# A change to a kernel

A Trainium2 kernel in raw Bass. Each change is traced through the code before it is run; then its result is given, and at the end why.

## The inputs

From the reference program:

~~~python
D_MODEL = 2048
BATCH = 1
SEQ = 256
DEPTH = 2
CHUNK = 64
Q_BLOCK = 128
D_DIFF = D_MODEL // 2
DIFF_HEAD_DIM = 128
DIFF_QK_HALF = DIFF_HEAD_DIM // 2
N_DIFF_HEADS = D_DIFF // DIFF_HEAD_DIM
DIFF_SCALE = 1.0 / math.sqrt(DIFF_QK_HALF)
D_POOL = D_MODEL // 4
POOL_WINDOWS = (2, 4, 8, 16)
N_POOL_GROUPS = len(POOL_WINDOWS)
POOL_GROUP = D_POOL // N_POOL_GROUPS
CONV_CH = D_MODEL // 4
CONV_K = 31
D_IN = 3 * D_DIFF + D_POOL + 2 * CONV_CH
D_MIX = D_DIFF + D_POOL + CONV_CH
D_FF = ((8 * D_MODEL // 3 + 127) // 128) * 128
FFN_CONV_K = 3
RMS_EPS = 1e-6
LN_EPS = 1e-5
kernel_name = "hybrid_diffattn_pool_conformer_convffn"
_drawn_inputs = setup_inputs
def setup_inputs(seed: int = 0) -> dict:
    key = jax.random.key(seed)
    ks = jax.random.split(key, 24)
    f32 = jnp.float32
    nrm = lambda k, shape, scale: jax.random.normal(k, shape, f32) * scale
    L = DEPTH
    return {
        "x": jax.random.normal(ks[0], (BATCH, SEQ, D_MODEL), f32),
        "norm_mix": 1.0 + nrm(ks[1], (L, D_MODEL), 0.05),
        "w_in": nrm(ks[2], (L, D_MODEL, D_IN), D_MODEL ** -0.5),
        "lam_q1": nrm(ks[3], (L, DIFF_QK_HALF), 0.1),
        "lam_k1": nrm(ks[4], (L, DIFF_QK_HALF), 0.1),
        "lam_q2": nrm(ks[5], (L, DIFF_QK_HALF), 0.1),
        "lam_k2": nrm(ks[6], (L, DIFF_QK_HALF), 0.1),
        "diff_head_gain": 1.0 + nrm(ks[7], (L, N_DIFF_HEADS, DIFF_HEAD_DIM), 0.05),
        "pool_w": nrm(ks[8], (L, N_POOL_GROUPS, POOL_GROUP, POOL_GROUP), POOL_GROUP ** -0.5),
        "pool_scale": 1.0 + nrm(ks[9], (L, D_POOL), 0.1),
        "conv_dw_w": nrm(ks[10], (L, CONV_K, CONV_CH), CONV_K ** -0.5),
        "conv_dw_b": nrm(ks[11], (L, CONV_CH), 0.02),
        "conv_ln_g": 1.0 + nrm(ks[12], (L, CONV_CH), 0.05),
        "conv_ln_b": nrm(ks[13], (L, CONV_CH), 0.02),
        "conv_pw_w": nrm(ks[14], (L, CONV_CH, CONV_CH), CONV_CH ** -0.5),
        "conv_pw_b": nrm(ks[15], (L, CONV_CH), 0.02),
        "w_out": nrm(ks[16], (L, D_MIX, D_MODEL), D_MIX ** -0.5),
        "norm_ffn": 1.0 + nrm(ks[17], (L, D_MODEL), 0.05),
        "w_ffn_in": nrm(ks[18], (L, D_MODEL, 2 * D_FF), D_MODEL ** -0.5),
        "ffn_conv_w": nrm(ks[19], (L, FFN_CONV_K, D_FF), FFN_CONV_K ** -0.5),
        "ffn_conv_b": nrm(ks[20], (L, D_FF), 0.02),
        "w_ffn_out": nrm(ks[21], (L, D_FF, D_MODEL), D_FF ** -0.5),
        "final_norm": 1.0 + nrm(ks[22], (D_MODEL,), 0.05),
    }
def setup_inputs(seed=0):
    import zlib
    import numpy as np
    out = dict(_drawn_inputs(seed))
    spreads = {}
    factors = {'conv_dw_b': 3.396, 'conv_ln_b': 7.193, 'conv_pw_b': 4.502, 'ffn_conv_b': 4.652}
    for name, (base, spread) in spreads.items():
        noise = np.random.default_rng([zlib.crc32(name.encode()), seed]).standard_normal(out[name].shape)
        drawn = base * np.exp(spread * noise) if base else spread * noise
        out[name] = __import__('jax').numpy.asarray(drawn.astype(out[name].dtype))
    for name, factor in factors.items():
        out[name] = (out[name] * factor).astype(out[name].dtype)
    return out
~~~

## The kernel

This version passes the check below. Parts that the changes do not touch are left out, as marked.

~~~python
import math
LAYERS = 2
DM = 2048
S = 256
P = 128
KC = DM // P
NH = 8
HALF = 64
CHUNK = 64
FF = 5504
FC = FF // P
POOL_WINDOWS = (2, 4, 8, 16)
CONV_K = 31
PAD = CONV_K - 1
NT = 4
RING = 4
PB = 8
PIECE = PB * P
# ... lines 19 to 23 left out
CJ = FC // NT
CR = FC - CJ * NT
DP = (FC + 1) // 2
# ... lines 27 to 29 left out
CT = C0 + CJ * 16
D0 = CT + 12
PIECES = D0 + 4 * DP
# ... lines 33 to 35 left out
TC = TB + 16
TT = TC + CJ * 8
TD = TT + 2 * NT
TILES = TD + 16
CREDIT = 8
DONE0, SLOT0 = 1, 1
LO0 = 1
# ... lines 43 to 59 left out
COLS = NT * P
# ... lines 61 to 64 left out
def group_ends():
    ends = [(g * 8 + 7, TA[g] + A_TILES[g] - 1) for g in range(9)]
    ends += [(B0 + 8 * g + 7, TB + 4 * g + 3) for g in range(4)]
    for j in range(CJ):
        ends += [(C0 + 16 * j + 7, TC + 8 * j + 3), (C0 + 16 * j + 15, TC + 8 * j + 7)]
# ... lines 70 to 75 stand in the diff
    return idx + 1 - sum(1 for e in ENDS if e <= idx)
def lam_init(l):
    return 0.8 - 0.6 * math.exp(-0.3 * l)
STEPS = {"dve": 235, "loop": 5, "pool": 5}
SEEN = {}
def program(nc, xT, wstream, params, lamv, consts, poolw, pww, gain_rows, outT):
    import concourse.bass as bass
    from concourse import mybir
    from contextlib import ExitStack
    f32, f32r = mybir.dt.float32, mybir.dt.float32r
    ALU, ACT, AX = mybir.AluOpType, mybir.ActivationFunctionType, mybir.AxisListType
    ctx = ExitStack()
    with ctx:
        def sb(name, shape, dt=f32, where=ctx):
# ... lines 90 to 104 stand in the diff
        whi = sb("whi", [P, RING, PIECE], f32r)
        wlo = sb("wlo", [P, RING, PIECE], f32r)
        con = sb("con", [P, NCON])
        par = sb("par", [P, NPAR + 1])
# ... lines 109 to 113 left out
        sq = sb("sq", [P, 2, S])
        half = sb("half", [P, NT, S])
        gt = sb("gt", [P, NT, S + 2])
# ... lines 117 to 136 left out
            ratio = sb("ratio", [P, NH, 2], f32, mixers)
            hs = sb("hs", [P, NH, 2], f32, mixers)
            hr = sb("hr", [P, NH, 2], f32, mixers)
        hidden0 = sb("hidden0", [P, FC, 2 * S], f32r, until_last_ffn)
# ... lines 141 to 146 stand in the diff
        MISC = ps[7][:, 0:S]
        PWISE = (ps[7][:, 0:S], ps[7][:, S:2 * S])
        POOLED = [ps[4][:, 0:S], ps[5][:, 0:S], MISC, ps[6][:, 0:S]]
        HEADS = POOLED
        PAIRS = (S0[:, 0:S], S0[:, S:2 * S])
        MAPS = [AT] * (NH - 1) + [S1]
# ... lines 153 to 156 left out
        raw_landed = [sem(f"raw_landed{s}") for s in range(RING)]
        hi_ready = sem("hi_ready")
        lo_ready = sem("lo_ready")
        slot_free = sem("slot_free")
        acc_done = sem("acc_done")
        evacuated = sem("evacuated")
# ... lines 163 to 223 left out
        hidden_ready = sem("hidden_ready")
        x_turned, x_copied = sem("x_turned"), sem("x_copied")
        gains_landed = sem("gains_landed")
        token_squared = sem("token_squared")
# ... lines 228 to 233 stand in the diff
        HALVES = 28 + 2 * FC
        HC = 28
        DVE_STEPS, DVE_LOOP = STEPS["dve"], STEPS["loop"]
        POOL_STEPS = STEPS["pool"]
        FFG = CJ + 1
        class Steps:
            def __init__(self, eng, s):
                self.eng, self.sem, self.base, self.n = eng, s, 0, 0
            def rebase(self, base):
                self.base, self.n = base, 0
            def step(self, ins):
                ins.then_inc(self.sem, 1)
# ... lines 246 to 251 stand in the diff
            sp.dma_start(raw[:, 0, 0:PIECE // 2], wstream[0, :, 0:PIECE // 2]).then_inc(half_landed, 16)
            sp.dma_start(raw[:, 0, PIECE // 2:], wstream[0, :, PIECE // 2:]).then_inc(raw_landed[0], 16)
            def load_x(part):
                c, n = X_PARTS[part]
                sp.dma_start(x[:, c:c + n, :], xT[:, c:c + n, :]).then_inc(x_loaded[part], 16)
            for s in range(1, RING):
                if s > 1:
                    load_x(s)
                sp.dma_start(raw[:, s, :], wstream[s, :, :]).then_inc(raw_landed[s], 16)
            for part in (4, 5):
                load_x(part)
            def load(r, s):
# ... lines 264 to 274 stand in the diff
                else:
                    sp.wait_ge(back_scaled, 2 - t)
                sp.dma_start(outT[:, t, c * COLS:c * COLS + COLS], xt[:, t, c * COLS:c * COLS + COLS]).then_inc(stored[q], 16)
            for q in range(len(STORES)):
                sp.wait_ge(stored[q], 16)
        @block.scalar
        def _(act):
            def gain_hi(c, gains):
                nc.scalar.activation(xg[:, c, 0:S], x[:, c, :], ACT.Copy,
                                     scale=par[:, gains + c:gains + c + 1]).then_inc(xhi_ready, 1)
            def high_half(s, a, b, done):
                nc.scalar.activation(whi[:, s, a:b], raw[:, s, a:b], ACT.Copy).then_inc(done, 1)
            act.dma_start(x[:, 0:2, :], xT[:, 0:2, :]).then_inc(x_loaded[0], 16)
            act.dma_start(par[:, P_NN:P_NN + KC], params[LAYERS][:, 0:KC]).then_inc(gain_loaded, 16)
            act.dma_start(x[:, 2:4, :], xT[:, 2:4, :]).then_inc(x_loaded[1], 16)
            act.wait_ge(evacuated, CREDIT)
# ... lines 291 to 297 left out
            act.wait_ge(raw_landed[0], 16)
# ... lines 299 to 305 left out
            for l in range(LAYERS):
                hidden = hidden_of[l]
                def hi(idx, rel, count=None):
# ... lines 309 to 311 left out
                    if isinstance(idx, int):
                        old = idx - RING
# ... lines 314 to 350 left out
                hooks = {}
                def at(idx, fn, *args):
                    hooks.setdefault(idx, []).append((fn, args))
                def run(a, b):
                    for idx in range(a, b):
                        hi(idx, idx)
                        for fn, args in hooks.get(idx, ()):
                            fn(*args)
# ... lines 359 to 420 left out
                def head_squares(h):
                    act.wait_ge(head_done, l * NH + h + 1)
                    nc.scalar.activation(qT[:, h, :], OUT, ACT.Copy).then_inc(head_copied, 1)
# ... lines 424 to 436 left out
                def pool_hi(*tiles):
                    for i in tiles:
                        act.wait_ge(pool_done, l * 4 + i + 1)
                        nc.scalar.activation(mix[:, 8 + i, 0:S], POOLED[i], ACT.Copy,
                                             scale=par[:, P_PS + i:P_PS + i + 1]).then_inc(phi_ready, 1)
                def copy_turned(u):
# ... lines 443 to 453 stand in the diff
                def gate_halves(j, tile, nt):
                    if isinstance(j, int) and j == 0:
                        act.wait_ge(evacuated, l * TILES + TC + CREDIT)
                    else:
                        act.wait_ge(hidden_ready, l * FFG + j)
                    halves(tile, range(nt))
                def gate_taps(j, nt):
                    act.wait_ge(gate_ready, l * FFG + j + 1)
# ... lines 462 to 466 left out
                def gate_silu(j, nt):
                    act.wait_ge(taps_done, l * FC + j * NT + nt)
                    nc.scalar.activation(y[:, 0:nt, :], y[:, 0:nt, :], ACT.Silu).then_inc(silu_ready, 1)
                def up_halves(j, tile, nt):
                    act.wait_ge(evacuated, l * TILES + tile + CREDIT)
                    halves(tile, [4 + i for i in range(nt)])
                def hidden_hi(j, nt):
                    act.wait_ge(hid_ready, l * FFG + j + 1)
                    nc.scalar.activation(hidden[:, bass.ds(j * NT, nt), 0:S], half[:, 0:nt, :],
                                         ACT.Copy).then_inc(hidhi_ready, 1)
# ... lines 477 to 513 left out
                    put(c + 2 * ng + 2, up_halves, j, tile + NT, nt)
                    put(c + 2 * ng + 4, hidden_hi, j, nt)
                pair_hooks(at, 0, C0, TC, 8, NT)
                pair_hooks(at, CJ, CT, TT, 6, CR)
                if l < LAYERS - 1:
# ... lines 519 to 528 stand in the diff
                act.wait_ge(evacuated, l * TILES + CREDIT - 4)
                gain_hi(4, P_NN)
                gain_hi(5, P_NN)
                act.wait_ge(acc_done, l * TILES + DONE0)
# ... lines 533 to 541 left out
                act.wait_ge(evacuated, l * TILES + CREDIT)
# ... lines 543 to 545 left out
                with act.Fori(1, CJ) as j:
                    own = {}
                    pair_hooks(lambda k, *f: own.setdefault(k, []).append(f), j, 0, j * 8 + TC, 8, NT)
                    for rel in range(5, 21):
                        old = C0 + rel - RING
                        count = (("tile", l * TILES + j * 8 + ENDS[old] + 1 + DONE0) if old in ENDS else
                                 ("slot", l * SLOT_INCS + j * 14 + slot_count(old) + SLOT0))
                        s = (C0 + rel) % RING
                        landed = (l * (PIECES // RING) + j * 4 + (C0 + rel - s) // RING + 1) * 16
# ... lines 555 to 561 stand in the diff
            nc.scalar.activation(rt[:], rt[:], ACT.Sqrt, bias=eps[:, 0:1], scale=1.0 / DM).then_inc(token_rms, 1)
            act.wait_ge(token_rstd, 1)
            for c in range(3):
                o = xt[:, 0, c * COLS:c * COLS + COLS]
                nc.scalar.activation(o, o, ACT.Copy, scale=rt[:, 0:1]).then_inc(front_scaled[0], 1)
        @block.vector
        def _(dve):
            st = Steps(dve, dve_step)
            step, settle = st.step, st.settle
            step(nc.vector.memset(eps[:, 0:1], 1e-6))
            step(nc.vector.memset(eps[:, 1:2], 1e-5))
            nc.vector.memset(credit[:, 1:2], 0.0).then_inc(evacuated, CREDIT)
            nc.vector.memset(held[:, 0:1], 0.0).then_inc(acc_done, DONE0)
            nc.vector.memset(held[:, 1:2], 0.0).then_inc(slot_free, SLOT0)
            nc.vector.memset(half[:, 0, :], 0.0).then_inc(zeros_ready, 1)
            def gain_lo(c, gains, count):
                dve.wait_ge(xhi_ready, count)
                nc.vector.scalar_tensor_tensor(out=xg[:, c, S:2 * S], in0=x[:, c, :],
                                               scalar=par[:, gains + c:gains + c + 1], in1=xg[:, c, 0:S],
                                               op0=ALU.mult, op1=ALU.subtract).then_inc(xg_ready, 1)
            def low_half(s, a, b, done, count):
                dve.wait_ge(done, count)
                nc.vector.tensor_tensor(wlo[:, s, a:b], raw[:, s, a:b], whi[:, s, a:b], ALU.subtract).then_inc(lo_ready, 1)
# ... lines 585 to 593 left out
            for l in range(LAYERS):
                hidden = hidden_of[l]
# ... lines 596 to 600 left out
                def add_halves(tile, banks, dst, h0, scales=None):
                    for i, b in enumerate(banks):
                        dve.wait_ge(half_ready, l * HALVES + h0 + i + 1)
                        if scales:
                            ins = nc.vector.scalar_tensor_tensor(out=dst[i], in0=ps[b][:, 0:S], scalar=scales[i],
                                                                 in1=half[:, i, :], op0=ALU.mult, op1=ALU.add)
                        else:
                            ins = nc.vector.tensor_tensor(dst[i], ps[b][:, 0:S], half[:, i, :], ALU.add)
# ... lines 609 to 638 left out
                def conv(a, b):
                    for n in range(a, b):
# ... lines 641 to 646 left out
                        ins = nc.vector.scalar_tensor_tensor(out=gt[:, i, 0:S], in0=glu[:, i, k:k + S], scalar=w,
# ... lines 648 to 757 left out
                def lam_products():
# ... lines 759 to 763 left out
                    nc.vector.tensor_reduce(mx[:, 0, 0:2], lam_prod.rearrange("p (m d) -> p m d", m=2),
                                            AX.X, ALU.add).then_inc(lam_dots, 1)
# ... lines 766 to 780 left out
                def residual_sums(g, tile, banks):
                    for i, b in enumerate(banks):
                        dve.wait_ge(acc_done, l * TILES + tile + i + 1 + DONE0)
                        step(nc.vector.tensor_tensor(half[:, i, :], ps[b][:, 0:S], x[:, 4 * g + i, :], ALU.add))
                        settle()
                        nc.vector.tensor_tensor(x[:, 4 * g + i, :], ps[b][:, S:2 * S], half[:, i, :],
                                                ALU.add).then_inc(evacuated, 1)
# ... lines 788 to 799 stand in the diff
                    o = xt[:, :, g * COLS:g * COLS + COLS]
                    step(nc.vector.tensor_tensor(o, o, gains[:, None, g * COLS:g * COLS + COLS].to_broadcast([P, 2, COLS]),
                                                 ALU.mult))
                def gate_sums(j, tile, h0, nt):
                    add_halves(tile, range(nt), [gt[:, i, 2:] for i in range(nt)], h0)
                    nc.vector.tensor_tensor(gt[:, 0:nt, 2:], gt[:, 0:nt, 2:], rbc(nt), ALU.mult).then_inc(gate_ready, 1)
                def gate_taps(j, nt):
                    for k in (1, 0):
                        for i in range(nt):
                            col = P_FF + (j * NT + i) * 4 + k
                            if k:
                                dve.wait_ge(tap_ready, l * FC + j * NT + i + 1)
                            else:
                                settle(nt - 1 - i)
                            ins = nc.vector.scalar_tensor_tensor(out=y[:, i, :], in0=gt[:, i, k:k + S],
# ... lines 815 to 823 left out
                def hidden_product(j, nt):
                    dve.wait_ge(silu_ready, l * FFG + j + 1)
# ... lines 826 to 835 left out
                hooks = {}
                def at(idx, fn, *args):
                    hooks.setdefault(idx, []).append((fn, args))
                def run(a, b):
                    for idx in range(a, b):
                        lo(idx, idx)
                        for fn, args in hooks.get(idx, ()):
                            fn(*args)
# ... lines 844 to 894 left out
                pair_hooks(at, 0, C0, TC, 8, NT)
                pair_hooks(at, CJ, CT, TT, 6, CR)
                if l < LAYERS - 1:
                    for g in range(3):
# ... lines 899 to 907 stand in the diff
                lo(3, 3)
                for c in range(6, 12):
                    gain_lo(c, P_NN, l * 32 + c + 1)
                run(4, 5)
                for c in range(12, KC):
                    gain_lo(c, P_NN, l * 32 + c + 1)
                run(5, C0 + 21)
                before = st.n
                with dve.Fori(1, CJ) as j:
                    st.rebase(l * DVE_STEPS + START + before + (j - 1) * DVE_LOOP)
                    own = {}
                    pair_hooks(lambda k, *f: own.setdefault(k, []).append(f), j, 0, j * 8 + TC, 8, NT)
                    for rel in range(5, 21):
                        lo(j * 16 + C0 + rel, C0 + rel)
                        for f in own.get(rel, ()):
                            f[0](*f[1:])
# ... lines 924 to 935 stand in the diff
            nc.vector.reciprocal(rt[:], rt[:]).then_inc(token_rstd, 1)
            dve.wait_ge(token_rstd, 1)
            settle()
            for c in range(3):
                o = xt[:, 1, c * COLS:c * COLS + COLS]
                nc.vector.tensor_scalar(o, o, rt[:, 1:2], None, ALU.mult).then_inc(front_scaled[1], 1)
            for t in (1, 0):
                nc.vector.scalar_tensor_tensor(out=xt[:, t, FRONT:DM], in0=xt[:, t, FRONT:DM], scalar=rt[:, t:t + 1],
                                               in1=gains[:, FRONT:DM], op0=ALU.mult, op1=ALU.mult).then_inc(back_scaled, 1)
        @block.gpsimd
        def _(pool):
            st = Steps(pool, pool_step)
            step, settle = st.step, st.settle
            pool.wait_ge(consts_loaded, 16)
            START = st.n
            for l in range(LAYERS):
# ... lines 952 to 955 left out
                nc.gpsimd.tensor_tensor(sq[:, 0, :], sq[:, 0, :], sq[:, 1, :], ALU.add).then_inc(presummed, 1)
# ... lines 957 to 973 left out
        def _(pe):
# ... lines 975 to 977 left out
            for l in range(LAYERS):
                hidden = hidden_of[l]
# ... lines 980 to 984 left out
                hooks = {}
                def at(idx, fn, *args):
                    hooks.setdefault(idx, []).append((fn, args))
                def arrived(idx, j=None):
                    pe.wait_ge(lo_ready, l * PIECES + idx + 1 + LO0)
                def group(piece0, tile, free, banks, nk, moving, ready=None, rel0=None, hook=True):
                    nt = len(banks)
                    rel0 = piece0 if rel0 is None else rel0
                    blocks = [(k, i) for k in range(nk) for i in range(nt)]
                    npieces = -(-len(blocks) // PB)
                    whole = npieces - 2 if len(blocks) % PB else npieces
                    batches = [(p,) for p in range(whole)]
                    if whole < npieces:
                        batches.append((whole, whole + 1))
                    for batch in batches:
                        order = [(p, blk, k, i) for p in batch
# ... lines 1001 to 1003 left out
                        first_of = {p: min(n for n, o in enumerate(order) if o[0] == p) for p in batch}
                        last_of = {p: max(n for n, o in enumerate(order) if o[0] == p) for p in batch}
                        for n in range(0, len(order), 2):
                            pair = order[n:n + 2]
# ... lines 1008 to 1020 left out
                            for m, (p, blk, k, i) in enumerate(pair):
                                last = low_product(banks[i], (rel0 + p) % RING, blk, moving(k), k == nk - 1)
# ... lines 1023 to 1030 left out
                def v_group(piece0, tile, free, banks):
                    for p in range(8):
                        s = (piece0 + p) % RING
                        arrived(piece0 + p)
                        order = [(kk, t) for kk in range(2) for t in range(2)]
                        if p in (0, 7):
                            order.sort(key=lambda o: o[1])
                        for n, (kk, t) in enumerate(order):
                            k, bank = 2 * p + kk, ps[banks[t]][:]
                            if k == 0:
                                pe.wait_ge(evacuated, l * TILES + free[t] + CREDIT)
                            xh = xg[:, k, t * P:t * P + P]
                            xl = xg[:, k, S + t * P:S + t * P + P]
                            wh = whi[:, s, kk * 512:kk * 512 + 512]
                            wl = wlo[:, s, kk * 512:kk * 512 + 512]
                            nc.tensor.matmul(bank, xh, wh, start=k == 0, stop=False)
                            nc.tensor.matmul(bank, xh, wl, start=False, stop=False)
                            last = nc.tensor.matmul(bank, xl, wh, start=False, stop=k == KC - 1)
# ... lines 1049 to 1056 left out
                def stats(n):
# ... lines 1058 to 1060 left out
                    last = mm(ps[4][:, 0:S], ones, ssq[:])
                    if n == 0:
                        mm(ps[4][:, S:S + 1], ssq[:, 0:P], ones[:, 0:1])
                        last = mm(ps[4][:, S + 1:S + 2], ssq[:, P:S], ones[:, 0:1])
# ... lines 1065 to 1071 left out
                def pointwise(pair):
# ... lines 1073 to 1077 left out
                    for d in (2 * pair, 2 * pair + 1):
                        for c in range(4):
                            last = mm(PWISE[d % 2], pw_sb[:, c, d * P:d * P + P], gt[:, c, 0:S], c == 0, c == 3)
                    last.then_inc(pw_done, 1)
                def scores(h):
# ... lines 1083 to 1087 left out
                    for b in range(2):
                        for m, bank in enumerate((S0, S1)):
                            rows = slice(HALF * m, HALF * m + HALF)
                            last = mm(bank[:, b * P:P + 2 * P * b], qT[rows, h, b * P:b * P + P],
                                      kT[rows, h, 0:P * (b + 1)])
                    last.then_inc(scores_done, 1)
                def transpose_att(h):
# ... lines 1095 to 1099 left out
                    for n in range(3):
                        last = nc.tensor.transpose(MAPS[h][:, n * P:n * P + P], att[:, h % 2, n * P:n * P + P], ident)
# ... lines 1102 to 1112 left out
                def transpose_head(h, region):
# ... lines 1114 to 1120 left out
                    for b in range(2):
                        last = nc.tensor.transpose(region[:, b * P:b * P + P], qT[:, h, b * P:b * P + P], ident)
# ... lines 1123 to 1187 left out
                for u in range(2):
                    group(CT + 6 * u, 0, [TT - 8 + 4 * u + i + 1 for i in range(CR)], range(4 * u, 4 * u + CR),
                          KC, x_moving)
                def turn_x(u):
                    g, t = divmod(u, 2)
                    if u < 2:
                        pe.wait_ge(evacuated, l * TILES + TD + CREDIT)
                    else:
                        pe.wait_ge(x_copied, u - 1)
# ... lines 1197 to 1239 stand in the diff
                        tile = TD + 4 * u
                        group(d * (2 * DP) + D0 + DP * u, 0, [d * 8 + (tile + i + 1 - 8) for i in range(4)],
                              range(4 * u, 4 * u + 4), FC, lambda k: hidden[:, k, :],
                              (lambda k: pe.wait_ge(hidden_ready, l * FFG + k // NT + 1) if k % NT == 0 else None)
                              if u == 0 else None, rel0=D0 + DP * u, hook=False)
    assert SEEN == STEPS, (SEEN, STEPS)
def lay_out(a):
# ... lines 1247 to 1249 left out
    def blocks(w, cols, chunks):
        nt = cols[1] // P
        n = len(chunks) * nt
        out = np.zeros((-(-n // PB), PB, P, P), f)
        b = w.reshape(-1, P, w.shape[1])[chunks][:, :, cols[0]:cols[0] + cols[1]]
        out.reshape(-1, P, P)[:n] = b.reshape(len(chunks), P, nt, P).transpose(0, 2, 1, 3).reshape(n, P, P)
        return out.transpose(0, 2, 1, 3).reshape(-1, P, PIECE)
    stream = []
    for l in range(LAYERS):
        every = list(range(KC))
        for c in A_COLS:
            stream.append(blocks(a["w_in"][l], (c, 512), every))
        for g in range(4):
            stream.append(blocks(a["w_out"][l], (512 * g, 512), list(B_CHUNKS)))
        for j in range(CJ + 1):
# ... lines 1265 to 1273 stand in the diff
    params = np.zeros((LAYERS + 1, P, NPAR), f)
    for l in range(LAYERS):
        q = params[l]
        q[:, P_NF:P_NF + KC] = col(a["norm_ffn"][l])
        q[:, P_NN:P_NN + KC] = col(a["norm_mix"][l + 1] if l + 1 < LAYERS else a["final_norm"])
# ... lines 1279 to 1313 left out
~~~

## The check

Each version is built for the chip and then run in the instruction-level simulator with its race detector on. The run must end, and the outputs must be finite and agree with the reference within bounds. A version can fail by a data race, a semaphore race, a deadlock, NaN or inf, wrong values, a read of memory that it has not written, or a refusal by the build. The simulator fills memory that was never written with NaN and refuses most reads of bytes that still belong to an earlier tile.

## Change 1, to the kernel above

~~~diff
--- before.py
+++ after.py
@@ -70,6 +70,37 @@
     ends += [(CT + 5, TT + NT - 1), (CT + 11, TT + 2 * NT - 1)]
     ends += [(D0 + DP * g + DP - 1, TD + 4 * g + 3) for g in range(4)]
     return ends
+PAIRED = [(9 + 4 * i, 10 + 4 * i) for i in range(8)]
+SINGLE = [k for k in range(FC) if not any(k in pair for pair in PAIRED)]
+LEAD = (9, 5)
+PARTS = ("own", "ed", "gh", "f")
+def last_units(u):
+    lead, rest = SINGLE[:LEAD[u]], SINGLE[LEAD[u]:]
+    units = [(k,) for k in lead]
+    for i, pair in enumerate(PAIRED):
+        units += [pair, (rest[2 * i],), (rest[2 * i + 1],)]
+    return units + [(k,) for k in rest[2 * len(PAIRED):]]
+def last_slots():
+    slots, piece = [], 0
+    for u in range(2):
+        for unit in last_units(u):
+            for part in PARTS if len(unit) == 2 else ("one",):
+                slots.append((u, part, unit, piece))
+            piece += len(unit)
+    return slots, piece
+LAST, LAST_PIECES = last_slots()
+LAST_F = [max(n for n, o in enumerate(LAST) if o[0] == u and o[1] == "f") for u in range(2)]
+LAST_ONE = [max(n for n, o in enumerate(LAST) if o[0] == u) for u in range(2)]
+RAW_READ = {}
+for _n, (_u, _part, _unit, _piece) in enumerate(LAST):
+    if _part in ("one", "gh"):
+        RAW_READ[_piece] = _n
+    elif _part == "ed":
+        RAW_READ[_piece + 1] = _n
+C_BANKS = (((0, 2), (1, 3)), ((4, 6), (5, 7)))
+M1, M7, M6, M5 = range(4)
+Q_BANKS = ((4, 5, 6, 7), (0, 1, 2, 3))
+LAST_TAIL = 3
 ENDS = dict(group_ends())
 SLOT_INCS = PIECES - len(ENDS)
 def slot_count(idx):
@@ -90,15 +121,21 @@
             return where.enter_context(nc.sbuf_tensor(name, shape, dt))
         def sem(name):
             return ctx.enter_context(nc.semaphore(name))
+        with ExitStack() as after_turn:
+            combs1 = sb("combs1", [P, 4, 4, 2 * P], f32r, after_turn)
         x = sb("x", [P, KC, S])
-        sb("offset0", [P, 16])
         with ExitStack() as until_ffn_out:
+            sb("offset0", [P, 16], f32, until_ffn_out)
             xg = sb("xg", [P, KC, 2 * S], f32r, until_ffn_out)
+        with ExitStack() as until_gains:
+            combs0 = sb("combs0", [P, 4, 4, 2 * P], f32r, until_gains)
+        gains = sb("gains", [P, DM])
+        sb("rest", [P, DM])
         xt = sb("xt", [P, 2, DM])
-        gains = sb("gains", [P, DM])
         ss = sb("ss", [P, 2, NT])
         rt = sb("rt", [P, 2])
-        sb("rest", [P, KC * 2 * S - 3 * DM - 16])
+        sb("rest1", [P, 6])
+        combs = (combs0, combs1)
         ssq = sb("ssq", [P, S])
         sb("offset1", [P, 240])
         raw = sb("raw", [P, RING, PIECE])
@@ -141,6 +178,10 @@
         until_last_ffn.close()
         hidden1 = sb("hidden1", [P, FC, 2 * S], f32r)
         hidden_of = (hidden0, hidden1)
+        fsum = sq[:].rearrange("p a b -> p (a b)")
+        half_flat, gt_flat = half[:].rearrange("p a b -> p (a b)"), gt[:].rearrange("p a b -> p (a b)")
+        m1_copy, upper = half_flat[:, 0:COLS], half_flat[:, COLS:2 * COLS]
+        right, lower = gt_flat[:, 0:COLS], gt_flat[:, COLS:2 * COLS]
         ps = [ctx.enter_context(nc.psum_tensor(f"bank{b}", [P, 512], f32)) for b in range(8)]
         S0, S1, AT = ps[4], ps[5], ps[6]
         OUT = AT[:, 0:S]
@@ -228,6 +269,11 @@
         token_summed, token_rms, token_rstd = sem("token_summed"), sem("token_rms"), sem("token_rstd")
         front_scaled = [sem(f"front_scaled{t}") for t in range(2)]
         back_scaled = sem("back_scaled")
+        sum_ready = sem("sum_ready")
+        combs_added, combs_hi, combs_ready = sem("combs_added"), sem("combs_hi"), sem("combs_ready")
+        m1_copied = sem("m1_copied")
+        products_read = sem("products_read")
+        strips_added = sem("strips_added")
         dve_step = sem("dve_step")
         pool_step = sem("pool_step")
         stored = [sem(f"stored{q}") for q in range(len(STORES))]
@@ -246,6 +292,15 @@
                 self.n += 1
             def settle(self, back=0):
                 self.eng.wait_ge(self.sem, self.base + self.n - back)
+        LL = LAYERS - 1
+        LAST0 = LL * PIECES + D0
+        def last_landed(piece):
+            return ((LAST0 + piece) // RING + 1) * 16
+        def last_acc(u, i):
+            return LL * TILES + TD + 8 * u + i + 1 + DONE0
+        def strip(u, f, t):
+            c = (2 * u + f) * COLS
+            return xt[:, t, c:c + COLS]
         block = ctx.enter_context(nc.Block())
         @block.sync
         def _(sp):
@@ -264,11 +319,13 @@
                 sp.wait_ge(lo_ready, r * RING + (s - RING + 1) + LO0)
                 sp.dma_start(raw[:, s, :], wstream[bass.ds(r * RING + s, 1), :, :]
                              .rearrange("o p c -> p (o c)")).then_inc(raw_landed[s], 16)
-            with sp.Fori(1, LAYERS * PIECES // RING) as r:
+            with sp.Fori(1, LAST0 // RING) as r:
                 for s in range(RING):
                     load(r, s)
-            for s in range(2):
-                load(LAYERS * PIECES // RING, s)
+            for piece in range(LAST_PIECES):
+                old = RAW_READ[piece - RING] if piece >= RING else piece - RING
+                sp.wait_ge(lo_ready, LAST0 + old + 1 + LO0)
+                sp.dma_start(raw[:, piece % RING, :], wstream[LAST0 + piece, :, :]).then_inc(raw_landed[piece % RING], 16)
             for q, (t, c) in enumerate(STORES):
                 if c < 3:
                     sp.wait_ge(front_scaled[t], c + 1)
@@ -443,11 +500,42 @@
                     g, t = divmod(u, 2)
                     act.wait_ge(x_turned, u + 1)
                     nc.scalar.activation(xt[:, t, g * COLS:g * COLS + COLS], ps[6 + t][:], ACT.Copy).then_inc(x_copied, 1)
+                def last_hi(n):
+                    u, part, unit, piece = LAST[n]
+                    s, q = (D0 + n) % RING, sum(1 for o in LAST[:n] if o[1] == "f")
+                    if part in ("one", "own"):
+                        act.wait_ge(raw_landed[piece % RING], last_landed(piece))
+                        src = raw[:, piece % RING, :]
+                    elif part == "ed":
+                        act.wait_ge(sum_ready, 4 * q + 2)
+                        src = raw[:, (piece + 1) % RING, :]
+                    else:
+                        act.wait_ge(sum_ready, 4 * q + 4)
+                        src = raw[:, piece % RING, :] if part == "gh" else fsum
+                    old = n - RING
+                    if old in LAST_F:
+                        act.wait_ge(acc_done, last_acc(LAST_F.index(old), 3))
+                    elif old in LAST_ONE:
+                        act.wait_ge(acc_done, last_acc(LAST_ONE.index(old), 7))
+                    else:
+                        freed = old + 1 - sum(1 for e in LAST_F + LAST_ONE if e <= old)
+                        act.wait_ge(slot_free, LL * SLOT_INCS + slot_count(D0 - 1) + freed + SLOT0)
+                    wide = COLS if part == "f" else PIECE
+                    nc.scalar.activation(whi[:, s, 0:wide], src, ACT.Copy).then_inc(hi_ready, 1)
+                def combs_high(b):
+                    act.wait_ge(combs_added, b + 1)
+                    nc.scalar.activation(combs[b // 2][:, b % 2 * 2:b % 2 * 2 + 2, :, 0:P],
+                                         y[:].rearrange("p (i m) (n c) -> p i (m n) c", i=2, c=P), ACT.Copy).then_inc(combs_hi, 1)
+                def copy_m1(u):
+                    act.wait_ge(acc_done, last_acc(u, M1))
+                    if u:
+                        act.wait_ge(products_read, u)
+                    nc.scalar.activation(m1_copy, ps[Q_BANKS[u][M1]][:], ACT.Copy).then_inc(m1_copied, 1)
                 def load_gains():
                     act.dma_start(gains[:], gain_rows[0:1].partition_broadcast(P)).then_inc(gains_landed, 16)
                 def token_squares(g):
                     for t in range(2):
-                        act.wait_ge(evacuated, l * TILES + TD + 4 * g + (1 if t == 0 else NT) + CREDIT)
+                        act.wait_ge(strips_added, 2 * g + t + 1)
                         nc.scalar.activation(y[:, 2 * t:2 * t + 2, :].rearrange("p a b -> p (a b)"),
                                              xt[:, t, g * COLS:g * COLS + COLS], ACT.Square,
                                              accum_out=ss[:, t, g:g + 1]).then_inc(token_squared, 1)
@@ -519,10 +607,14 @@
                     at(D0 + DP + 3, residual_hi, 0, TD, P_NN)
                 else:
                     for u in range(8):
-                        at(D0 + 11 + 4 * u, copy_turned, u)
-                    at(D0 + 14, load_gains)
-                    for g in range(3):
-                        at(D0 + DP * (g + 1) + 3, token_squares, g)
+                        at(D0 + 5 + u, copy_turned, u)
+                    for b, n in enumerate((6, 8, 14, 20)):
+                        at(D0 + n, combs_high, b)
+                    for u in range(2):
+                        at(D0 + LAST_F[u] + RING, copy_m1, u)
+                    at(D0 + LAST_ONE[0] + 5, token_squares, 0)
+                    at(D0 + LAST_ONE[0] + 11, token_squares, 1)
+                    at(D0 + LAST_ONE[0] + 22, load_gains)
                 act.wait_ge(slot_free, l * SLOT_INCS + SLOT0)
                 hi(2, 2)
                 act.wait_ge(x_loaded[2], 16)
@@ -555,7 +647,15 @@
                         hi(j, C0 + rel, count=count + (landed,))
                         for f in own.get(rel, ()):
                             f[0](*f[1:])
-                run(CT + 5, PIECES + 2)
+                if l < LAYERS - 1:
+                    run(CT + 5, PIECES + 2)
+                else:
+                    run(CT + 5, D0 + RING)
+                    for n in range(RING, len(LAST)):
+                        last_hi(n)
+                        for fn, args in hooks.get(D0 + n, ()):
+                            fn(*args)
+                    token_squares(2)
             nc.scalar.activation(credit[:, 0:1], eps[:, 0:1], ACT.Sqrt)
             token_squares(3)
             act.wait_ge(token_summed, 1)
@@ -788,12 +888,85 @@
                 def residual_lo(g, first, gains):
                     for c in range(4 * g, 4 * g + NT):
                         gain_lo(c, gains, l * 32 + KC + first + c + 1)
-                def token_sums(g):
-                    dve.wait_ge(x_copied, 2 * g + 2)
+                def last_lo(n):
+                    u, part, unit, piece = LAST[n]
+                    s, q = (D0 + n) % RING, sum(1 for o in LAST[:n] if o[1] == "f")
+                    first, second = piece % RING, (piece + 1) % RING
+                    a, b = raw[:, first, 0:COLS], raw[:, first, COLS:PIECE]
+                    c, d = raw[:, second, 0:COLS], raw[:, second, COLS:PIECE]
+                    if part == "own":
+                        dve.wait_ge(raw_landed[first], last_landed(piece))
+                        dve.wait_ge(raw_landed[second], last_landed(piece + 1))
+                        if q:
+                            dve.wait_ge(lo_ready, LAST0 + max(m for m in range(n) if LAST[m][1] == "f") + 1 + LO0)
+                        nc.vector.tensor_tensor(fsum, a, c, ALU.add).then_inc(sum_ready, 1)
+                        nc.vector.tensor_tensor(c, c, d, ALU.add).then_inc(sum_ready, 1)
+                    dve.wait_ge(hi_ready, LAST0 + n + 1)
+                    if part == "f":
+                        nc.vector.tensor_tensor(wlo[:, s, 0:COLS], fsum, whi[:, s, 0:COLS], ALU.subtract).then_inc(lo_ready, 1)
+                    else:
+                        src = raw[:, second if part == "ed" else first, :]
+                        nc.vector.tensor_tensor(wlo[:, s, :], src, whi[:, s, :], ALU.subtract).then_inc(lo_ready, 1)
+                    if part == "own":
+                        dve.wait_ge(sum_ready, 4 * q + 2)
+                        dve.wait_ge(lo_ready, LAST0 + n + 1 + LO0)
+                        nc.vector.tensor_tensor(a, a, c, ALU.add).then_inc(sum_ready, 1)
+                        dve.wait_ge(sum_ready, 4 * q + 3)
+                        nc.vector.tensor_tensor(b, b, a, ALU.add).then_inc(sum_ready, 1)
+                def combs_add(b):
+                    dve.wait_ge(hidden_ready, l * FFG + FFG)
+                    if b == 0:
+                        dve.wait_ge(acc_done, l * TILES + TD + DONE0)
+                    elif b == 2:
+                        dve.wait_ge(x_turned, 8)
+                    k = PAIRED[2 * b][0]
+                    pairs = hidden[:, k:k + 8, :].rearrange("p (i j) c -> p i j c", j=4)[:, :, 0:2, :]
+                    r = half[:].rearrange("p (i j) c -> p i j c", i=2)
+                    step(nc.vector.tensor_tensor(r, pairs[:, :, :, 0:S], pairs[:, :, :, S:2 * S], ALU.add))
+                    settle()
+                    a11, a12, a21, a22 = r[:, :, 0, 0:P], r[:, :, 1, 0:P], r[:, :, 0, P:S], r[:, :, 1, P:S]
+                    y4 = y[:].rearrange("p (i m) (n c) -> p i (m n) c", i=2, c=P)
+                    step(nc.vector.tensor_tensor(y4[:, :, 0, :], a21, a22, ALU.subtract))
+                    step(nc.vector.tensor_tensor(y4[:, :, 2, :], a11, a21, ALU.subtract))
+                    settle(1)
+                    step(nc.vector.tensor_tensor(y4[:, :, 1, :], a11, y4[:, :, 0, :], ALU.subtract))
+                    settle()
+                    nc.vector.tensor_tensor(y4[:, :, 3, :], a12, y4[:, :, 1, :], ALU.subtract).then_inc(combs_added, 1)
+                def combs_low(b):
+                    dve.wait_ge(combs_hi, b + 1)
+                    o = combs[b // 2][:, b % 2 * 2:b % 2 * 2 + 2, :, :]
+                    nc.vector.tensor_tensor(o[:, :, :, P:2 * P], y[:].rearrange("p (i m) (n c) -> p i (m n) c", i=2, c=P),
+                                            o[:, :, :, 0:P], ALU.subtract).then_inc(combs_ready, 1)
+                def products_upper(u):
+                    bank = Q_BANKS[u]
+                    dve.wait_ge(x_copied, 4 * u + 4)
+                    dve.wait_ge(acc_done, last_acc(u, M5))
+                    dve.wait_ge(m1_copied, u + 1)
+                    o = strip(u, 0, 0)
+                    step(nc.vector.tensor_tensor(o, ps[bank[M1]][:], o, ALU.add))
+                    step(nc.vector.tensor_tensor(upper, ps[bank[M6]][:], m1_copy, ALU.subtract))
+                    settle()
+                    step(nc.vector.tensor_tensor(right, ps[bank[M5]][:], upper, ALU.add))
+                    settle()
+                    o = strip(u, 1, 0)
+                    step(nc.vector.tensor_tensor(o, right, o, ALU.add))
+                def products_lower(u):
+                    bank = Q_BANKS[u]
+                    step(nc.vector.tensor_tensor(lower, ps[bank[M7]][:], upper, ALU.subtract))
+                    settle()
+                    o = strip(u, 0, 1)
+                    step(nc.vector.tensor_tensor(o, lower, o, ALU.add))
+                    o = strip(u, 1, 1)
+                    step(nc.vector.tensor_tensor(o, right, o, ALU.add))
+                    settle()
+                    nc.vector.tensor_tensor(o, o, ps[bank[M7]][:], ALU.subtract).then_inc(products_read, 1)
+                def add_strips(u, f):
+                    settle()
+                    dve.wait_ge(products_read, u + 1)
                     for t in range(2):
-                        dve.wait_ge(acc_done, l * TILES + TD + 4 * g + t + 1 + DONE0)
-                        o = xt[:, t, g * COLS:g * COLS + COLS]
-                        nc.vector.tensor_tensor(o, ps[2 * g + t][:], o, ALU.add).then_inc(evacuated, 1 if t == 0 else NT - 1)
+                        dve.wait_ge(acc_done, last_acc(u, 4 + 2 * f + t))
+                        o = strip(u, f, t)
+                        nc.vector.tensor_tensor(o, ps[C_BANKS[u][f][t]][:], o, ALU.add).then_inc(strips_added, 1)
                 def token_gains(g):
                     dve.wait_ge(gains_landed, 16)
                     dve.wait_ge(token_squared, 2 * g + 2)
@@ -899,9 +1072,15 @@
                         at(D0 + DP * (g + 1) + 2, residual_sums, g, TD + 4 * g, [4 * (g % 2) + i for i in range(NT)])
                     at(D0 + DP + 3, residual_lo, 0, 16, P_NN)
                 else:
-                    for g in range(3):
-                        at(D0 + DP * (g + 1) + 2, token_sums, g)
-                        at(D0 + DP * (g + 1) + 4, token_gains, g)
+                    for b, n in enumerate((5, 7, 13, 19)):
+                        at(D0 + n, combs_add, b)
+                        at(D0 + n + 1, combs_low, b)
+                    for u in range(2):
+                        at(D0 + LAST_F[u] + RING, products_upper, u)
+                        at(D0 + LAST_F[u] + RING + 1, products_lower, u)
+                    for f in range(2):
+                        at(D0 + LAST_ONE[0] + RING, add_strips, 0, f)
+                        at(D0 + LAST_ONE[0] + 28 + 6 * f, token_gains, f)
                 lo(2, 2)
                 gain_lo(4, P_NN, l * 32 + 5)
                 gain_lo(5, P_NN, l * 32 + 6)
@@ -924,12 +1103,19 @@
                 SEEN["loop"] = st.n
                 st.rebase(l * DVE_STEPS + START)
                 st.n = before + (CJ - 1) * DVE_LOOP
-                run(CT + 5, PIECES + 2)
                 if l < LAYERS - 1:
+                    run(CT + 5, PIECES + 2)
                     residual_sums(3, TD + 12, [4 + i for i in range(NT)])
                     SEEN["dve"] = st.n
                 else:
-                    token_sums(3)
+                    run(CT + 5, D0 + RING)
+                    for n in range(RING, len(LAST)):
+                        last_lo(n)
+                        for fn, args in hooks.get(D0 + n, ()):
+                            fn(*args)
+                    add_strips(1, 0)
+                    token_gains(2)
+                    add_strips(1, 1)
             dve.wait_ge(token_squared, 8)
             nc.vector.tensor_reduce(rt[:], ss[:], AX.X, ALU.add).then_inc(token_summed, 1)
             dve.wait_ge(token_rms, 1)
@@ -1197,43 +1383,80 @@
                     for i in range(NT):
                         last = nc.tensor.transpose(ps[6 + t][:, i * P:i * P + P], x[:, 4 * g + i, t * P:t * P + P], ident)
                     last.then_inc(x_turned, 1)
-                def token_group(g):
-                    batches = [(p,) for p in range(DP - 2)] + [(DP - 2, DP - 1)]
-                    for batch in batches:
-                        order = [(p, kk, t) for p in batch for kk in range(2) if 2 * p + kk < FC for t in range(2)]
-                        if batch[0] == 0 or len(batch) == 2:
-                            order.sort(key=lambda o: o[2])
-                        first_of = {p: min(n for n, o in enumerate(order) if o[0] == p) for p in batch}
-                        last_of = {p: max(n for n, o in enumerate(order) if o[0] == p) for p in batch}
-                        for n, (p, kk, t) in enumerate(order):
-                            k, s, bank = 2 * p + kk, (D0 + DP * g + p) % RING, ps[2 * g + t][:]
-                            if n == first_of[p]:
-                                arrived(D0 + DP * g + p)
-                            if g == 0 and k % NT == 0 and t == 0:
-                                pe.wait_ge(hidden_ready, l * FFG + k // NT + 1)
-                            if k == 0:
-                                pe.wait_ge(evacuated, l * TILES + (TT + NT if g < 2 else TD) + CREDIT)
-                                if g == 3:
-                                    pe.wait_ge(x_copied, 8)
-                            xh = hidden[:, k, t * P:t * P + P]
-                            xl = hidden[:, k, S + t * P:S + t * P + P]
-                            wh = whi[:, s, kk * COLS:kk * COLS + COLS]
-                            wl = wlo[:, s, kk * COLS:kk * COLS + COLS]
-                            nc.tensor.matmul(bank, xh, wh, start=k == 0, stop=False)
-                            nc.tensor.matmul(bank, xh, wl, start=False, stop=False)
-                            last = nc.tensor.matmul(bank, xl, wh, start=False, stop=k == FC - 1)
-                            if k == FC - 1:
-                                last.then_inc(acc_done, 1 if t == 0 else NT - 1)
-                            elif n == last_of[p]:
-                                last.then_inc(slot_free, 1)
-                        for p in batch:
-                            for fn, args in hooks.get(D0 + DP * g + p, ()):
-                                fn(*args)
+                def three(bank, xh, xl, wh, wl, first, last):
+                    nc.tensor.matmul(ps[bank][:], xh, wh, start=first, stop=False)
+                    nc.tensor.matmul(ps[bank][:], xh, wl, start=False, stop=False)
+                    return nc.tensor.matmul(ps[bank][:], xl, wh, start=False, stop=last)
+                def tokens(k, t):
+                    return hidden[:, k, t * P:t * P + P], hidden[:, k, S + t * P:S + t * P + P]
+                def weights(n, f):
+                    s = (D0 + n) % RING
+                    return whi[:, s, f * COLS:f * COLS + COLS], wlo[:, s, f * COLS:f * COLS + COLS]
+                def ones_from(slots):
+                    u = LAST[slots[0]][0]
+                    if slots[0] == 0:
+                        pe.wait_ge(evacuated, l * TILES + TT + NT + CREDIT)
+                    elif LAST[slots[0] - 1][0] < u:
+                        pe.wait_ge(products_read, u)
+                    begun = slots[0] and LAST[slots[0] - 1][0] == u
+                    for f in range(2):
+                        for t in range(2):
+                            for n in slots:
+                                k = LAST[n][2][0]
+                                if f == t == 0:
+                                    arrived(D0 + n)
+                                    if u == 0:
+                                        pe.wait_ge(hidden_ready, l * FFG + k // NT + 1)
+                                last = three(C_BANKS[u][f][t], *tokens(k, t), *weights(n, f), not begun, n in LAST_ONE)
+                                if n in LAST_ONE:
+                                    last.then_inc(acc_done, 1)
+                                elif f == t == 1:
+                                    last.then_inc(slot_free, 1)
+                def seven(n):
+                    u, part, (k1, k2), piece = LAST[n]
+                    i = PAIRED.index((k1, k2))
+                    first, final = i == 0, i == len(PAIRED) - 1
+                    def comb(m):
+                        o = combs[i // 4][:, i % 4, m, :]
+                        return o[:, 0:P], o[:, P:2 * P]
+                    arrived(D0 + n)
+                    if part == "own":
+                        pe.wait_ge(combs_ready, i // 2 + 1)
+                        if first:
+                            if u == 0:
+                                pe.wait_ge(evacuated, l * TILES + TD + CREDIT)
+                            else:
+                                pe.wait_ge(strips_added, 4)
+                        last = three(Q_BANKS[u][M1], *tokens(k1, 0), *weights(n, 0), first, final)
+                        if final:
+                            last.then_inc(acc_done, 1)
+                        three(C_BANKS[u][0][0], *tokens(k2, 0), *weights(n, 1), False, False).then_inc(slot_free, 1)
+                    elif part == "ed":
+                        last = three(Q_BANKS[u][M7], *comb(2), *weights(n, 0), first, final)
+                        if final:
+                            last.then_inc(acc_done, 1)
+                        three(C_BANKS[u][1][0], *comb(3), *weights(n, 1), False, False).then_inc(slot_free, 1)
+                    elif part == "gh":
+                        if first and u == 0:
+                            pe.wait_ge(x_copied, 8)
+                        last = three(Q_BANKS[u][M6], *comb(1), *weights(n, 0), first, final)
+                        if final:
+                            last.then_inc(acc_done, 1)
+                        three(C_BANKS[u][0][1], *tokens(k2, 1), *weights(n, 1), False, False).then_inc(slot_free, 1)
+                    else:
+                        last = three(Q_BANKS[u][M5], *comb(0), *weights(n, 0), first, final)
+                        last.then_inc(acc_done if final else slot_free, 1)
                 if l == LAYERS - 1:
                     for u in range(8):
-                        at(D0 + 8 + 4 * u, turn_x, u)
-                    for g in range(4):
-                        token_group(g)
+                        at(D0 + 1 + u, turn_x, u)
+                    for n in range(len(LAST) - LAST_TAIL):
+                        if LAST[n][1] == "one":
+                            ones_from([n])
+                        else:
+                            seven(n)
+                        for fn, args in hooks.get(D0 + n, ()):
+                            fn(*args)
+                    ones_from(list(range(len(LAST) - LAST_TAIL, len(LAST))))
                     break
                 with pe.Fori(0, 2) as d:
                     for u in range(2):
@@ -1265,9 +1488,18 @@
             n = 512 if j < CJ else CR * P
             for u in range(2):
                 stream.append(blocks(a["w_ffn_in"][l], (u * FF + 512 * j, n), every))
-        for g in range(4):
-            stream.append(blocks(a["w_ffn_out"][l], (512 * g, 512), list(range(FC))))
-    stream.append(np.zeros((2, P, PIECE), f))
+        if l < LAYERS - 1:
+            for g in range(4):
+                stream.append(blocks(a["w_ffn_out"][l], (512 * g, 512), list(range(FC))))
+    w = a["w_ffn_out"][LAYERS - 1].reshape(FC, P, 2, 2, COLS)
+    last = []
+    for u in range(2):
+        for unit in last_units(u):
+            if len(unit) == 1:
+                last.append(w[unit[0], :, u])
+            else:
+                last += [w[list(unit), :, u, f].transpose(1, 0, 2) for f in range(2)]
+    stream.append(np.stack(last).reshape(LAST_PIECES, P, PIECE))
     wstream = np.concatenate(stream)
     def col(v):
         return v.reshape(-1, P).T
~~~

### Trace

1. Hunks in order.
- Constants: `PAIRED`, `SINGLE`, `LAST`, `RAW_READ`, `C_BANKS`, `Q_BANKS`.
- SBUF: `combs1` under `x`; `combs0` under `gains`+`rest`, all over the old `xg`.
- Views: `fsum` on `sq`; `m1_copy`/`upper` on `half`; `right`/`lower` on `gt`.
- Semaphores: `sum_ready`, `combs_*`, `m1_copied`, `products_read`, `strips_added`.
- SP: new tail of loads.
- ACT: `last_hi`, `combs_high`, `copy_m1`, new hook positions.
- DVE: `last_lo`, `combs_add/low`, `products_*`, `add_strips`.
- PE: `ones_from`, `seven` replace `token_group`.
- Host: last `w_ffn_out` repacked, zero pieces dropped.

2. Schedule by hand. FC=43, 16 chunks in 8 pairs, 27 singles. For u=0 slots 0–8 are leads, pair i has own/ed/gh/f at 9+6i..12+6i, then two ones. `LAST_F[0]`=54, `LAST_ONE[0]`=58. For u=1 leads are 59–63, pairs 64+6i, `LAST_F[1]`=109, `LAST_ONE[1]`=117. That makes 118 slots and 86 pieces. The latest hook is 109+4+1=114, below 118.

3. Host and loads. C0=104, CT=264, D0=276, PIECES=364, LAST0=640, a multiple of 4, so `piece % RING` is the right slot. The loop covers rings 1..159, pieces up to 639. Stream length is 364+276+86=726, which matches. `w[list(unit), :, u, f]` has indices split by a slice, so the pair axis comes first: (2,P,512), and the transpose gives [k1|k2] per f. A single gives [f0|f1].

4. Algebra. `a`=b11, `b`=b21, `c`=b12, `d`=b22. fsum=b11+b12; c'=b12+b22; a'=b11+b12+b22; b'=b21+a'. The combs are y0=a21−a22, y1=a11−y0, y2=a11−a21, y3=a12−y1.
 - upper=M6−M1, and right=M5+upper expands to a11b12+a11b22−a21b22+a22b22. Adding y3·b22 leaves a11b12+a12b22.
 - lower=M7−upper=a21b11−a22(b11+b12+b22). Adding a22·b' leaves a21b11+a22b21.
 - right−M7=a21b12+a22b22.
 - C11=M1+a12b21.
All four are right, and `C_BANKS[u][f][t]` matches each addend.

5. Are in-place raw edits ordered? `own`: DVE waits both landings, writes fsum and c, then waits hi n and issues lo. Then `dve.wait_ge(lo_ready, LAST0 + n + 1 + LO0)` precedes the write of a, and `4 * q + 3` precedes b. ACT's read of the first piece ended before hi_ready. ACT reads c' after 4q+2 and a',b' after 4q+4; q excludes the current f. fsum is rewritten only after the prior f's lo_ready. `c` is rewritten straight after fsum reads it: a write after a read on one queue. The Trainium skill says ACT/DVE are strict FIFO and, on the Vector engine, the next op starts after the pipe empties; its stale case is read after write. Likely closed.

6. SP reuse: `RAW_READ` is gh's slot for the first piece and ed's for the second. The a+c read of c is known complete by 4q+3, before ed's lo. For pair 0 the pieces are 9,10; pieces 13,14 need slots 11 and 10, while slot 15 is their first use. No cycle.

7. Ring counts for whi/wlo. Each own/ed/gh gives one slot_free; f gives slot_free or, at the final pair, acc_done; ones give slot_free at f=t=1, except slots 58 and 117. `freed` subtracts just these ends. At n=58 old=54: `last_acc(0,3)`, and M1, M7, M6, M5 finish in that order. At n=62 old=58: index 7. The tail's slots 115–117 need old 111–113, done before the tail. Counts agree.

8. Can the early x turns deadlock? `turn_x(0)` moved to slot 1 and waits `evacuated` TD. The DVE hooks for the last gate group are left out, but inside `Fori` only rel 5..20 run, where ACT's `hidden_hi` sits at c+2·8+4=20. The same offsets at CT with 6 give at most D0+4. hi(4) needs slot 0 only, already issued by PE. So evacuation and all hidden parts come by D0+4. `turn_x(u)` at slot 1+u waits copy u−2, on ACT at slot 3+u, which needs slot u−1 freed. This closes.

9. `combs_add(0)` at D0+5 waits hidden_ready 11; by step 8 those are issued at D0+4 on the same queue. `combs_high(0)` at 6 follows, `combs_low(0)` at 6, and PE needs it at 9. combs_add(2) at 13 needs x_turned 8, given at PE slot 8. M6's first write to bank 6 at slot 11 waits x_copied 8; copy 7 is at ACT slot 12, whose hi needs slot 8 free and sum_ready 4, both independent of slot 11. No cycle.

10. Memory reuse. combs1 is 16 KiB over `x`; its first ACT write follows combs_added 3, after x_turned 8. combs0 is written after acc_done TD, past every xg matmul. `xt` starts 16 KiB in, beyond combs0, and its copies follow PE's turns. `gains` overlays comb pairs 0 and 1, last read at slot 73; `load_gains` sits at ACT slot 80, after slot 76 is freed. `rest` is unwritten. The old tail summed to 8186 floats beside 8192 for xg, so small tiles are padded or nearly so; the new sum is 8208 or slightly more, at least the 16+8192 needed. Growth is negligible.

11. half, gt, y, sq. Comb batches rewrite half only after settled reads, and y only after combs_hi and the low pass. copy_m1 waits M1, and for u=1 products_read 1. fsum is 512 floats, gt offers 1032 of the 1024 needed. The combs views have at most three free dims, and (m n) merges at step 128. Each tensor_tensor has at most one PSUM input.

12. Banks. u=0: C on 0–3, Q on 4–7; u=1 swaps. PE slot 59 waits products_read 1, produced at DVE slots 58/59, whose hi needs old 54/55. PE slot 64 waits strips_added 4, produced at DVE slot 62, whose hi needs 58. DVE reads bank 4 after m1_copied, so ACT and DVE do not meet there. First flags fall on the first lead one of each u and on pair 0's products only; each group owns a whole bank.

13. Tail. products(1) at 113/114 need M5 of slot 109; `add_strips(1,0)`, `token_gains(2)` and ACT's `token_squares(2)` interlock 5,6 then token_squared 6; `add_strips(1,1)` gives 7,8. `STEPS` is checked at layer 0 only, whose steps are unchanged. New waits are each on single-producer counters.

14. Weighing. No fault stands. The riskiest access is `combs_add` reading hidden at D0+5 on the queue that produces it, closed by the rel≤20 window. Residual risk lies in omitted hook lines, accuracy bounds and allocation padding. The forecast is a pass.

Verdict before the run: it passes the check (chance of passing: 84 in 100).

### Result

The version passed the check. It also gave the right result on a Trainium2 chip.

## Why change 1 passed

A near version failed with a data race:

~~~text
PsumBankConflict: PSUM bank conflict (core 0): DVE READ(bank4) and the earlier Activation READ(bank4) both use PSUM bank 4, partitions 0-31, and nothing orders them: the earlier instruction is Activation instruction #1360 and engine DVE is only synchronized with Activation instructions through #1359.
Prior Instruction I-2727 : ACT Activation wait:S[acc_done]>=290 out=[dt.float32@half_set:[[1024, 128], [1, 512]]] in=[dt.float32@bank4_set:[[512, 128], [1, 512]], 0, 1, 0] func=ActivationFunctionType.Copy  update:S[m1_copied]++1
[cut]
~~~

From that version to this one:

~~~diff
--- before.py
+++ after.py
@@ -942,7 +942,7 @@
                     dve.wait_ge(x_copied, 4 * u + 4)
                     dve.wait_ge(acc_done, last_acc(u, M5))
+                    dve.wait_ge(m1_copied, u + 1)
                     o = strip(u, 0, 0)
                     step(nc.vector.tensor_tensor(o, ps[bank[M1]][:], o, ALU.add))
-                    dve.wait_ge(m1_copied, u + 1)
                     step(nc.vector.tensor_tensor(upper, ps[bank[M6]][:], m1_copy, ALU.subtract))
                     settle()
~~~

The easiest place to break is the bank of the product M1. When its last matmul increments `acc_done`, two engines want it: Activation runs `nc.scalar.activation(m1_copy, ps[Q_BANKS[u][M1]][:], ACT.Copy)`, and DVE in `products_upper` reads `ps[bank[M1]][:]` into the strip. For u=0 both are bank 4. `dve.wait_ge(acc_done, last_acc(u, M5))` orders DVE only behind PE.

The passing version puts `dve.wait_ge(m1_copied, u + 1)` before the first sum, so the copy is over before DVE reads. In the near version that wait stood just below that sum: it protected `m1_copy`, read by the `upper` subtraction, but not the bank. The message names exactly this pair, a DVE read of bank4 against Activation instruction #1360 (I-2727), which updates `m1_copied`; DVE was synchronized only through #1359.

The rule is in the message and the Trainium skill's PSUM page: two engines may not use one bank and quadrant at once, two reads included. That page reports a collision error and wrong data on silicon; no chip run of the near version is shown. Other orders on reused banks hold through `evacuated`, `x_copied`, `products_read` and `strips_added`.

The trace in hindsight. The forecast was right. Step 12 decided it: "DVE reads bank 4 after m1_copied" is the order that the near version lacks. Step 14 instead ranked `combs_add` as riskiest.

Step 5 is false in "the next op starts after the pipe empties": the Vector engine page adds that a next op that is not held starts earlier. No wait stands between fsum's read of `c` and the rewrite of `c`.

Step 13 is false in "`STEPS` is checked at layer 0 only": `SEEN["loop"] = st.n` stands outside the `if` and runs in both layers. `SEEN["dve"]` is layer 0's, the line that sets `SEEN["pool"]` is not printed, and the diff leaves the loop body unchanged. Step 13 is also false in "single-producer counters": DVE posts the first counts of `acc_done` and `slot_free` with its memsets of `held`, and PE posts the later ones.

Recounted and right: slots 54, 58, 109, 117, the 118 slots, 86 pieces, 726 stream pieces and 8208 floats. Steps 8, 9 and 10 leaned on left-out lines; the result settles those, the padding and the accuracy.

To carry over. When a change makes a second engine read a PSUM bank that another engine also reads, check that the wait on the first reader's semaphore stands before the first access to the bank, not merely before the use of the copied data.
